# A change to a kernel

A Trainium2 kernel in Tile. Each change is traced through the code before it is run; then its result is given, and at the end why.

## The inputs

From the reference program:

~~~python
D_MODEL = 1024
BATCH = 1
SEQ = 256
DEPTH = 1
MEM_LEN = 256
HD = 64
SB_HEADS = 8
FOX_HEADS = 8
MEM_HEADS = 4
MEM_HD = 128
D_SB = SB_HEADS * HD
D_FOX = FOX_HEADS * HD
D_MEM = MEM_HEADS * MEM_HD
N_BRANCH = 3
D_FF = 4 * D_MODEL
BLOCK_Q = 128
EPS = 1e-6
NEG_INF = -1e30
SPLITS = (D_SB, D_SB, D_SB, D_FOX, D_FOX, D_FOX, FOX_HEADS, D_MEM, N_BRANCH * D_MODEL)
D_IN = sum(SPLITS)
DEPTH_2 = 2
N_A_LAYERS = DEPTH_2 // 2
N_B_LAYERS = DEPTH_2 - N_A_LAYERS
Q_BLOCK = 128
NEG_INF_2 = -1e30
NORM_EPS = 1e-6
NSA_HEADS = 16
NSA_GROUPS = 4
NSA_HPG = NSA_HEADS // NSA_GROUPS
NSA_DH = 64
CMP_BLOCK = 32
CMP_STRIDE = 16
CMP_HIDDEN = 256
SLC_BLOCK = 64
SLC_TOP = 16
WINDOW = 512
FORCE_SCORE = 1e4
NSA_IN_WIDTH = NSA_HEADS * NSA_DH + 6 * NSA_GROUPS * NSA_DH + 3 * NSA_HEADS
MLA_HEADS = 8
QK_NOPE = 128
QK_ROPE = 64
MLA_V = 128
Q_LORA = 384
KV_LORA = 256
ROPE_THETA = 10000.0
FFN_HIDDEN = -(-8 * D_MODEL // (3 * 256)) * 256
_drawn_inputs = setup_inputs
def setup_inputs(seed=0):
    out = dict(first_inputs(seed))
    for name, value in second_inputs(seed + 1).items():
        if name != "x":
            out[name + "_2"] = value
    return out
def setup_inputs(seed=0):
    import zlib
    import numpy as np
    out = dict(_drawn_inputs(seed))
    spreads = {}
    factors = {'g_mix_norm': 4.832,
     'g_mem_norm': 8.0,
     'g_fox_q': 8.0,
     'g_fox_k': 8.0,
     'g_mem_q': 8.0,
     'g_mem_k': 8.0,
     'g_mlp_norm': 2.959,
     'a_attn_norm_2': 7.691,
     'a_q_norm_2': 8.0,
     'a_kcmp_norm_2': 8.0,
     'a_kslc_norm_2': 8.0,
     'a_kwin_norm_2': 8.0,
     'a_cmp_pos_k_2': 8.0,
     'a_cmp_pos_v_2': 8.0,
     'a_cmp_k_b1_2': 8.0,
     'a_cmp_v_b1_2': 38.463,
     'kv_norm_2': 8.0,
     'kv_c_norm_2': 8.0,
     'kv_k_norm_2': 8.0,
     'b_attn_norm_2': 8.0,
     'b_q_a_norm_2': 8.0,
     'b_q_norm_2': 8.0,
     'ffn_norm_2': 4.067}
    for name, (base, spread) in spreads.items():
        noise = np.random.default_rng([zlib.crc32(name.encode()), seed]).standard_normal(out[name].shape)
        drawn = base * np.exp(spread * noise) if base else spread * noise
        out[name] = jnp.asarray(drawn.astype(out[name].dtype))
    for name, factor in factors.items():
        out[name] = (out[name] * factor).astype(out[name].dtype)
    return out
~~~

## The kernel

This version passes the check below. Parts that the changes do not touch are left out, as marked.

~~~python
# ... lines 1 to 5 stand in the diff
from concourse import mybir
from concourse.masks import make_identity
from concourse._compat import with_exitstack
F32 = mybir.dt.float32
F32R = mybir.dt.float32r
BF16 = mybir.dt.bfloat16
I32 = mybir.dt.int32
AF = mybir.ActivationFunctionType
ALU = mybir.AluOpType
AX = mybir.AxisListType
P = 128
T = 256
# ... lines 18 to 23 left out
def _r(a, n=P):
    return np.arange(a, a + n)
def _nsa_heads():
    return [(a, hg, hf, 4 * (2 * a + hf) + hg) for a in range(2) for hg in range(4) for hf in range(2)]
def _plan():
    it = []
# ... lines 30 to 35 stand in the diff
    o = {"sb_q": 0, "sb_k": 512, "sb_v": 1024, "fx_q": 1536, "fx_k": 2048, "fx_v": 2560, "f": 3072, "m_q": 3080,
         "gate": 3592}
    for j in range(4):
        f_tiles(f"m_q{j}", "w_in", 8, _r(o["m_q"] + j * P))
    t_tiles("sb_v", "w_in", 8, _r(o["sb_v"], 512))
    def sb_qk(p):
        f_tiles(f"sb_q{p}", "w_in", 8, _r(o["sb_q"] + p * P))
# ... lines 43 to 50 left out
    fc = np.full(P, -1)
# ... lines 52 to 74 left out
    heads = _nsa_heads()
    gcols = np.array([2560 + h * 3 + br for br in range(3) for (_, _, _, h) in heads])
    qcols = [np.concatenate([_r(h * 64, 64) for (aa, _, _, h) in heads if aa == a]) for a in range(2)]
    t_tiles("a_gk", "a_w_in_2", 8, np.concatenate([_r(1536, 256), gcols]))
    t_tiles("a_q0", "a_w_in_2", 8, qcols[0])
    t_tiles("a_kw", "a_w_in_2", 8, _r(2048, 256))
# ... lines 81 to 90 left out
    rows = [np.concatenate([_r(h * 64, 64) for (aa, g, _, h) in heads if (aa, g) == (a, hg)])
            for a in range(2) for hg in range(4)]
    for m in range(8):
        f_tiles(f"a_out{m}", "a_w_out_2", 8, _r(m * P), rows)
    def ffn(l):
        for m in range(FFN // P):
            f_tiles(f"g{l}{m}", f"ffn_w_gate_up_2@{l}", 8, _r(m * P))
            f_tiles(f"u{l}{m}", f"ffn_w_gate_up_2@{l}", 8, _r(FFN + m * P))
# ... lines 99 to 109 stand in the diff
        t_tiles(f"kn{c}", "kv_w_b_2", 2, np.concatenate([_r(256 * h, P) for h in hs]))
# ... lines 111 to 118 stand in the diff
    units, cur, w = [], [], 0
    for i, itm in enumerate(items):
# ... lines 121 to 128 left out
    for u, (_, n) in enumerate(units):
# ... lines 130 to 136 left out
ITEMS = _plan()
UNITS, CHUNKS = _pack(ITEMS)
WALL = P * sum(w for _, w in CHUNKS)
def _lay_weights(inputs):
    ws = {}
    def get(name):
        if name not in ws:
            base, _, l = name.partition("@")
# ... lines 145 to 151 left out
    for us, w in CHUNKS:
        buf = wall[off:off + P * w].reshape(P, w)
        for u, uo, _ in us:
            for i, o, n in UNITS[u][0]:
                _, name, rows, cols = ITEMS[i]
# ... lines 157 to 177 left out
def _lay_vectors(inputs):
    v = np.zeros((P, NVEC), np.float32)
    for n, w in _VEC:
        dst = v[:, VOFF[n]:VOFF[n] + w]
        if n in ("ffn0", "ffn1"):
            src = np.asarray(inputs["ffn_norm_2"])[int(n[-1])]
        elif n in ("q_nope", "rope_q"):
            src = np.asarray(inputs["b_q_norm_2"]).reshape(-1)
        elif n in ("k_nope", "rope_k"):
            src = np.asarray(inputs["kv_k_norm_2"]).reshape(-1)
        elif n in ("pos_k", "pos_v"):
            src = np.asarray(inputs[f"a_cmp_{n}_2"]).reshape(-1)
        else:
            src = np.asarray(inputs[n]).reshape(-1)
# ... lines 192 to 195 left out
        elif n == "b_forget":
            for q in range(4):
                for i in range(2):
                    dst[32 * q + 4 * i:32 * q + 4 * i + 4, 0] = src[4 * i + q]
        elif src.size == 64:
            dst[:64, 0] = src
            dst[64:, 0] = src
        else:
            dst[:] = src.reshape(w, P).T
    return v
_CST = [("maskTS", 128), ("maskST", 128), ("triN", 128), ("cos", 64), ("sin", 64), ("half", 2), ("blk", 8), ("fox", 9),
        ("flag", 1), ("alb", 896), ("cmpb", 512)]
COFF, _o = {}, 0
for _n, _w in _CST:
    COFF[_n] = _o
    _o += _w
NCST = _o
NC0, NC1 = COFF["cos"], COFF["alb"]
def _constants():
    c = np.zeros((P, NCST), np.float32)
# ... lines 216 to 221 left out
    put("triN", np.where(i[:, None] >= i[None, :], -1.0, 0.0))
    slopes = (np.float32(2.0) ** (-8.0 * np.arange(1, 17, dtype=np.float32) / np.float32(16))).astype(np.float32)
    def parts(v):
        v, out = np.asarray(v, np.float32), []
        for _ in range(3):
            p = (v.view(np.uint32) & np.uint32(0xFFFF0000)).view(np.float32)
            out.append(p)
            v = (v - p).astype(np.float32)
        return out
    alb = np.zeros((P, 896), np.float32)
    cb = np.zeros((P, 2, T), np.float32)
    for n, (a, hg, hf, h) in enumerate(_nsa_heads()):
        r = 32 * hg
        for k, (ps, pt) in enumerate(zip(parts(slopes[h:h + 1]), parts(-slopes[h] * i.astype(np.float32)))):
            o = 128 * (2 * a + hf)
            alb[r + k, o:o + 128], alb[r + k, 512:640], alb[r + k, 640:896] = ps, i, np.arange(T) - 128
            alb[r + 3 + k, o:o + 128], alb[r + 3 + k, 512:896] = pt, 1.0
        for j in range(16):
            for b in range(2):
                tt = i + P * b
                cb[:, b, n * 16 + j] = (-slopes[h] * (tt - (16.0 * j + 15.5))).astype(np.float32)
                cb[(16 * j + 31 > tt) | (j == 15), b, n * 16 + j] = NEG
    put("alb", alb)
    put("cmpb", cb)
    inv = (np.float32(10000.0) ** (-np.arange(0, 64, 2, dtype=np.float32) / np.float32(64))).astype(np.float32)
    t = np.arange(T, dtype=np.float32)
# ... lines 248 to 272 left out
        for u, (its, _) in enumerate(UNITS):
# ... lines 274 to 281 left out
        self.raws, self.tiles = {}, {}
# ... lines 283 to 307 left out
    def next(self, key):
        assert ITEMS[self.pos][0] == key, (ITEMS[self.pos][0], key)
        u, o, n = self.where[self.pos]
        self.pos += 1
        if u + self.ahead >= self.nunit:
            self.split(u + self.ahead)
            self.load(self.unit_chunk[u][0] + self.dma_ahead)
        hi, lo = self.tiles[u]
        return hi[:, o:o + n], lo[:, o:o + n]
class _Order:
    def __init__(self, **free):
        self.now, self.pend, self.free, self.done, self.seq = 0.0, [], dict(free), set(), 0
    def start(self, gen):
        self.pend.append([self.now, None, self.seq, gen])
        self.seq += 1
# ... lines 323 to 331 left out
    def cost(self, c):
        self.now += c
    def _ready(self, p):
        return p[0] <= self.now and (p[1] is None or p[1]())
    def pump(self):
        moved = True
        while moved:
            moved = False
            for p in sorted(self.pend, key=lambda q: q[2]):
                if self._ready(p):
                    moved = True
                    try:
                        y = next(p[3])
                    except StopIteration:
                        self.pend.remove(p)
                        break
                    if callable(y):
                        p[0], p[1] = self.now, y
                    else:
                        p[0], p[1] = self.now + y, None
                    break
# ... lines 353 to 363 left out
def kernel_body(ctx, tc, wall, xT, memT, vec_d, cst_d, out, dbg=None, upto=99):
    nc = tc.nc
    PS = bass.MemoryType.PSUM
    cp = ctx.enter_context(tc.tile_pool(name="cp", bufs=1))
    raw = ctx.enter_context(tc.tile_pool(name="raw", bufs=3))
    hl = ctx.enter_context(tc.tile_pool(name="hl", bufs=4))
    pools = {t: ctx.enter_context(tc.tile_pool(name="ps_" + t, bufs=n, space=PS)) for t, n in (("mm", 3), ("z", 5))}
    xp = ctx.enter_context(tc.tile_pool(name="xp", bufs=4))
    act = ctx.enter_context(tc.tile_pool(name="act", bufs=1))
    wk = ctx.enter_context(tc.tile_pool(name="wk", bufs=2))
# ... lines 374 to 392 stand in the diff
        mm(o, al, bh, stop=stop)
    vec = cp.tile([P, NVEC], F32, tag="vec", name="vec")
    cst = cp.tile([P, NC1 - NC0], F32, tag="cst", name="cst")
    xs = [xp.tile([P, 2, T], F32, tag="x", name=nm("x")) for _ in range(4)]
    def V(n, k=0, w=1):
        return vec[:, VOFF[n] + k:VOFF[n] + k + w]
# ... lines 399 to 408 left out
        nc.scalar.activation(y, y, AF.Exp, scale=-0.5)
# ... lines 410 to 414 left out
    def split_act(dh, dl, src, scale=None):
        if scale is None:
            nc.scalar.activation(dh, src, AF.Copy)
            nc.vector.tensor_sub(dl, src, dh.bitcast(F32))
        else:
            nc.scalar.activation(dh, src, AF.Copy, scale=scale)
            nc.vector.scalar_tensor_tensor(dl, src, scale, dh.bitcast(F32), op0=ALU.mult, op1=ALU.subtract)
    def b2(rb):
        return rb[:, None, :].to_broadcast([P, 2, T])
    def hl_tile(pool, tag, n, bufs=1):
        return (pool.tile([P, n, T], F32R, tag=tag + "h", name=nm(tag + "h"), bufs=bufs),
                pool.tile([P, n, T], F32R, tag=tag + "l", name=nm(tag + "l"), bufs=bufs))
    WP = {}
# ... lines 428 to 437 left out
    def acts(h, l, key):
        return Acts(lambda k: h[:, k, :], lambda k: l[:, k, :], key)
    def col_sums(ps, t):
        for tb in range(2):
# ... lines 442 to 453 left out
    class Norm:
        def __init__(self, gains, cols=True, rows=True):
# ... lines 456 to 513 left out
        def eps(self, tb):
            return self.e[:, tb:tb + 1]
    def norm(gain, pool=None, tag="xg"):
        h = (pool or act).tile([P, 8, T], F32R, tag=tag + "h", name=nm(tag + "h"))
        l = (pool or act).tile([P, 8, T], F32R, tag=tag + "l", name=nm(tag + "l"))
        return (gain, lambda k: h[:, k, :], lambda k: l[:, k, :])
# ... lines 520 to 526 stand in the diff
        return bank("mm")
    def t_group(key, kt, a, n, evac):
        its = []
        for tb in range(2):
            ps = get_bank()
            sl = slice(tb * P, (tb + 1) * P)
            for k in range(kt):
                ah, al = a(k)
                if tb == 0:
                    its.append(S.next(key))
                wh, wl = its[k]
                mm3(ps[:, :n], ah[:, sl], al[:, sl], wh, wl, start=(k == 0), stop=(k == kt - 1))
                E.cost(max(0.33, 3 * n * 0.422e-3))
                if k % 2 and k < kt - 1:
                    E.pump()
            E.start(evac(tb, ps))
            E.pump()
    def f_group(keys, kt, a, evac):
        ps = get_bank()
        pv_ = ps.rearrange("p (a b) -> p a b", a=2)
        for j, key in enumerate(keys):
            for k in range(kt):
                ah, al = a(k)
                wh, wl = S.next(key)
                mm3(pv_[:, j, :], wh, wl, ah, al, start=(k == 0), stop=(k == kt - 1))
                E.cost(0.33)
                if k % 4 == 3 and k < kt - 1:
                    E.pump()
        E.start(evac(pv_))
        E.pump()
    def head_norm(ps, nh, dh, eps, mul=1.0, n=None):
# ... lines 558 to 571 left out
        sl = slice(tb * P, (tb + 1) * P)
        split_act(dh[:, :, sl], dl[:, :, sl], ps[:, :nb * P].rearrange("p (b t) -> p b t", b=nb), gain)
    def normed(key, needs, nh, dh_, eps, dst, gain, mul=1.0, pre=None):
        w = nh * dh_
        def chain(tb, ps):
            yield E.need(*needs)
            if pre is not None:
                pre(tb, ps)
            f = head_norm(ps[:, :w], nh, dh_, eps(tb), mul)
            qn = wk.tile([P, 512], F32, tag="qn", name=nm("qn"), bufs=3)
            head_scale(qn[:, :w], ps[:, :w], f, nh)
            yield 6.0
            to_features(ps, qn, w // P, dst[0], dst[1], tb, gain)
            E.give("mm")
            E.done.add((key, tb))
        return chain
# ... lines 588 to 608 left out
    def v_pairs(tb, src, dst, fac):
        src = src.rearrange("p (a e d) -> p a e d", e=2, d=64)
# ... lines 611 to 622 left out
    def v_tile(pool, tag, n, bufs=1):
        ts = [pool.tile([P, 2, n, 192], F32R, tag=tag + c, name=nm(tag + c), bufs=bufs) for c in "hl"]
        for t in ts:
            nc.gpsimd.memset(t[:, :, :, 64:128].bitcast(F32), 0.0)
        return ts
# ... lines 628 to 655 stand in the diff
    def pv(o, v, pt, start, stop):
        W = pt[0].shape[-1]
# ... lines 658 to 663 stand in the diff
    def mask_ts(z):
        mm(diagonal(z), identb, maskTS, stop=True)
        E.cost(0.12)
    class Out:
# ... lines 668 to 673 left out
                E.give("z")
# ... lines 675 to 681 stand in the diff
                finish(self.o)
# ... lines 683 to 686 left out
    def heads(hs, finish, qf=None):
        out = Out(len(hs))
        for i, h in enumerate(hs):
            E.start(head(out, i, finish, qf, *h))
    def head(out, i, finish, qf, needs, scores, segs, factor, v, vneeds=()):
        yield E.need(*needs)
# ... lines 693 to 706 stand in the diff
        yield E.need(*vneeds)
        yield out.turn(i)
        out.put(i, v, pt, finish)
    def dump(i, xt):
# ... lines 711 to 717 stand in the diff
                if rb is None:
                    nc.vector.tensor_tensor(xs[i], ps, xs[i], op=ALU.add)
                else:
                    t = wk.tile([P, 2, T], F32, tag="tmp", name=nm("rt"))
                    nc.vector.tensor_tensor(t, ps, b2(rb), op=ALU.mult)
                    nc.vector.tensor_tensor(xs[i], t, xs[i], op=ALU.add)
                E.give("mm")
                if nrm is not None:
                    nrm.feed(i, xs[i])
                if last is not None:
                    last(i)
                E.done.add((tag, i))
# ... lines 730 to 738 stand in the diff
    nc.scalar.preload_act_table_set(LN_EXP)
    mems = [A.tile([P, 2, T], F32, tag="gate", name=nm("mem"), bufs=4) for _ in range(4)]
    def load_x(dst, src, k):
        nc.sync.dma_start(dst[k], src[:, 2 * k:2 * k + 2, :])
# ... lines 743 to 753 left out
    ident = cp.tile([P, P], F32, tag="ident", name="ident")
# ... lines 755 to 765 left out
    identb = cp.tile([P, P], BF16, tag="identb", name="identb")
    nc.vector.tensor_copy(identb, ident)
    onesN = cp.tile([P, P], F32R, tag="onesN", name="onesN")
# ... lines 769 to 781 left out
    maskTS = cp.tile([P, 2, P], BF16, tag="maskTS", name="maskTS")
    nc.vector.tensor_copy(maskTS, masks[:, None, COFF["maskTS"]:COFF["maskTS"] + 128].to_broadcast([P, 2, P]))
    maskST = cp.tile([P, 2, P], BF16, tag="maskST", name="maskST")
    nc.vector.tensor_copy(maskST, masks[:, None, COFF["maskST"]:COFF["maskST"] + 128].to_broadcast([P, 2, P]))
    triN = cp.tile([P, P], F32R, tag="triN", name="triN")
    nc.vector.tensor_copy(triN, masks[:, COFF["triN"]:COFF["triN"] + 128])
    xa = Nx.acts[0]
# ... lines 789 to 799 left out
    def mem_head(h):
        def scores(z):
            for tb, a, b in FULL:
                sl = slice(tb * P, (tb + 1) * P)
                mm3(z[:, a:b], mq[0][:, h, sl], mq[1][:, h, sl], mk[0][:, h, :], mk[1][:, h, :], start=(tb == 0),
                    stop=(tb == 1))
                E.cost(0.33)
# ... lines 807 to 813 left out
    def pair_v(v, a, e):
        c = slice(64 * e, 64 * e + 128)
        return lambda sb: (v[0][:, sb, a, c], v[1][:, sb, a, c])
    def sb_head(qk, p, e, ob):
        qh, ql = qk
        W = 384
        yield E.need(("sqk", p))
        yield E.has("z")
# ... lines 822 to 830 stand in the diff
        zw = z[:, :W]
        a = wtile("p", F32, W, 4)
        nc.scalar.activation(a, zw, AF.Abs)
        nc.scalar.activation(a, a, AF.Exp, scale=-1.0)
        nc.scalar.activation(a, a, AF.Ln, bias=1.0)
        s = wtile("p", F32, W, 4)
        nc.vector.scalar_tensor_tensor(s, zw, 0.0, a, op0=ALU.max, op1=ALU.add)
# ... lines 838 to 847 stand in the diff
        E.take("pt")
        w = wtile("p", F32, W, 4)
        nc.scalar.activation(w, zw, AF.Exp)
        ob.take(e, z)
        wh, wl = wtile("pth", F32R, W, 3), wtile("ptl", F32R, W, 3)
        split_act(wh, wl, w)
# ... lines 854 to 882 left out
        nc.scalar.activation(fa, f0, AF.Abs, bias=V("b_forget"))
        nc.scalar.activation(fa, fa, AF.Exp, scale=-1.0)
        nc.scalar.activation(fa, fa, AF.Ln, bias=1.0)
        nc.vector.tensor_scalar(f0, f0, V("b_forget"), 0.0, op0=ALU.add, op1=ALU.min)
        nc.vector.tensor_sub(f0, f0, fa)
        row = wk.tile([P, 512], F32, tag="sq", name="row")[:, :T]
        nc.gpsimd.memset(row, 1.0)
        Fc = wtile("p", F32, T, 4)
        nc.vector.tensor_tensor_scan(Fc, row, f0, 0.0, op0=ALU.mult, op1=ALU.add)
# ... lines 892 to 904 left out
    fq, fk = hl_tile(A, "q1", 4), hl_tile(A, "k1", 4)
# ... lines 906 to 919 left out
        def scores(z):
            for tb, a0, a1 in CAUSAL:
                sl = slice(tb * P, (tb + 1) * P)
                n = a1 - a0
                mm3(z[:, a0:a1], fq[0][b, p, sl], fq[1][b, p, sl], fk[0][b, p, 0:n], fk[1][b, p, 0:n], start=(tb == 0))
                mm(z[:, a0:a1], fx[0][r, h // 4, sl], fx[1][r, 0:n])
            mask_ts(z)
            E.cost(0.87)
# ... lines 928 to 930 left out
        heads([fox_head(p, e) for e in range(2)], finish_o(1, p, "O1"))
# ... lines 932 to 952 left out
    def branch(dp, i):
        def chain(ps):
# ... lines 955 to 961 left out
            if i == 2:
# ... lines 963 to 965 left out
                sl = slice(2 * (dp % 2), 2 * (dp % 2) + 2)
# ... lines 967 to 982 left out
    with tc.tile_pool(name="U", bufs=1) as U:
        us = {}
        def up(m):
            def chain(ps):
# ... lines 987 to 996 left out
                E.done.update([("u1", 2 * m), ("u1", 2 * m + 1)])
            f_group([f"up{2 * m + j}" for j in range(2)], 8, Nf.acts[0], chain)
        for m in range(16):
            up(m)
        Na = Norm([norm("a_attn_norm_2")])
        residual("down", 32, Acts(lambda k: us[k // 2][0][:, k % 2, :], lambda k: us[k // 2][1][:, k % 2, :], "u1"), Na)
# ... lines 1003 to 1012 stand in the diff
    cmpb = A.tile([P, 512], F32, tag="cmpb", name="cmpb")
    nc.gpsimd.dma_start(cmpb, cst_d[:, NC1 + 896:])
    albR = A.tile([P, 896], BF16, tag="albR", name="albR")
    nc.vector.tensor_copy(albR, alf)
# ... lines 1017 to 1023 stand in the diff
        nc.vector.tensor_scalar(nrs, Na.col(tb), -1.0, None, op0=ALU.mult)
        g = sm.tile([P, 48], F32, tag="ge", name=nm("ge"))
        nc.scalar.activation(g, ps[:, 256:304], AF.Exp, scale=nrs)
        nc.vector.tensor_scalar(g, g, 1.0, None, op0=ALU.add)
# ... lines 1028 to 1053 stand in the diff
            E.take("z")
# ... lines 1055 to 1092 stand in the diff
            kc = A.tile([P, 2, T], F32, tag="kc", name=nm("kc"))
            nc.vector.tensor_tensor(kc, ps, b2(Na.r), op=ALU.mult)
# ... lines 1095 to 1114 left out
    def hidden(n):
# ... lines 1116 to 1118 left out
        for k in range(16):
            wh, wl = S.next(f"c_{n}1")
            sl = slice(60 * k, 60 * k + P)
# ... lines 1122 to 1193 left out
        vb = A.tile([P, 2, 8, 64], F32, tag="aOl", name="vb")
# ... lines 1195 to 1198 left out
        vbt = [A.tile([P, 2, 4, 128], F32R, tag=g, name=nm("vb")) for g in ("bh", "bl")]
# ... lines 1200 to 1204 left out
    def cmp_probs():
# ... lines 1206 to 1211 left out
        for tb in range(2):
            sl = slice(tb * P, (tb + 1) * P)
# ... lines 1214 to 1219 left out
        pc = wk.tile([P, 512], F32, tag="qn", name="pc", bufs=3)
        nc.vector.tensor_tensor(pc, zc, cmpb, op=ALU.add)
        pcv = pc.rearrange("p (h j) -> p h j", j=16)
        cm = sm.tile([P, 32], F32, tag="cm", name="cm")
        nc.vector.tensor_reduce(cm, pcv, axis=AX.X, op=ALU.max)
# ... lines 1225 to 1227 left out
        nc.vector.tensor_reduce(cs, pcv, axis=AX.X, op=ALU.add)
# ... lines 1229 to 1233 left out
        for tb in range(2):
            for a in range(2):
                nc.tensor.transpose(zc[:, a * 256 + tb * P:a * 256 + (tb + 1) * P],
                                    pc[:, tb * 256 + a * P:tb * 256 + (a + 1) * P], ident)
                E.cost(0.11)
        pct = [A.tile([P, 2, T], F32R, tag=g, name=nm("pc")) for g in ("kc", "pcl")]
        split_act(pct[0], pct[1], zc.rearrange("p (a t) -> p a t", a=2))
        E.give("mm")
        cmpd["p"] = pct
# ... lines 1243 to 1258 stand in the diff
    if upto < 3:
        return xs
    def swiglu(l, n_in, nrm, last=None):
        with tc.tile_pool(name=f"G{l}", bufs=1) as U:
            us = {}
            r_ = (n_in.id, "r")
            def gate_up(m):
                def chain(ps):
# ... lines 1267 to 1269 left out
                    last = nc.scalar.activation(t[:, T:], t[:, :T], AF.Silu)
# ... lines 1271 to 1286 left out
    b3 = ctx.enter_context(ExitStack())
    A = b3.enter_context(tc.tile_pool(name="A3o", bufs=1))
    kv_parts = norm("kv_norm_2", pool=A, tag="bO")
    def layer_b_norm():
        return Norm([kv_parts, norm("b_attn_norm_2")], rows=False)
    Nb = swiglu(0, Ng, layer_b_norm)
# ... lines 1293 to 1299 stand in the diff
    def latent(keys, a, gain, width, tag):
        n = len(keys)
        h, l = hl_tile(A, tag, n)
        f = act.tile([P, 2], F32, tag="latf", name=nm("latf"), bufs=2)
        v = act.tile([P, 2], F32, tag="latv", name=nm("latv"), bufs=2)
        sqs = [None]
        def evac(js):
            def chain(ps):
                sq = wk.tile([P, 2, T], F32, tag="sq", name=nm("sql"))
                for i, j in enumerate(js):
                    split_act(h[:, j, :], l[:, j, :], ps[:, i, :], V(gain, j))
                    E.done.add((tag, j))
                nc.scalar.activation(sq[:, :len(js), :], ps[:, :len(js), :], AF.Square)
                sqs[0] = add_squares(sqs[0], sq, len(js))
                E.give("mm")
                if js[-1] == n - 1:
                    E.start(stats())
                return
                yield
            return chain
        def stats():
            yield 2.0
            yield E.need(cb)
            yield E.has("mm")
            E.take("mm")
            cs = col_sums(bank("mm"), sqs[0])
            nc.vector.scalar_tensor_tensor(v, cs, 1.0 / width, Nb.e, op0=ALU.mult, op1=ALU.add)
            E.give("mm")
            rsqrt(v, [P, 2], out=f)
            E.done.add((tag, "f"))
        for j0 in range(0, n, 2):
            js = list(range(j0, min(j0 + 2, n)))
            f_group([keys[j] for j in js], 8, a, evac(js))
        return acts(h, l, tag), f, v
# ... lines 1334 to 1346 left out
    def rope(dst, src, n, tb, nh):
# ... lines 1348 to 1350 left out
        s4 = src.rearrange("p h (e f) -> p h e f", e=2)
        for e in range(2):
            nc.vector.tensor_tensor(Bv[:, :, e, :], s4[:, :, 1 - e, :],
                                    tbl[:, tb, e, None, :].to_broadcast([P, nh, 32]), op=ALU.mult)
# ... lines 1355 to 1361 stand in the diff
    ek = A.tile([P, 2], F32, tag="ek", name="ek")
    def key_rope(ps):
        kt = wk.tile([P, 512], F32, tag="qn", name="kt", bufs=3)
        nc.scalar.activation(kt[:, :T], ps[:, 0, :], AF.Copy)
        yield 1.0
        yield E.need(cb)
        for tb in range(2):
            nc.tensor.transpose(ps[:, 0, tb * P:(tb + 1) * P], kt[:, tb * P:(tb + 1) * P], ident)
            E.cost(0.11)
        for tb in range(2):
# ... lines 1372 to 1376 left out
        for tb in range(2):
            rope(per[:, tb:tb + 1, :], pe[:, tb:tb + 1, :], "k", tb, 1)
        yield E.need(("ckv", "f"))
        nc.vector.tensor_scalar(pes, pes, 1.0 / 192, EPS, op0=ALU.mult, op1=ALU.add)
        nc.vector.tensor_tensor(ek, pes, vc, op=ALU.mult)
        for tb in range(2):
            nc.vector.tensor_scalar(per[:, tb, :], per[:, tb, :], fc[:, tb:tb + 1], vc[:, tb:tb + 1], op0=ALU.mult,
# ... lines 1384 to 1390 stand in the diff
    bv = [A.tile([P, 2, 8, P], F32R, tag=g, name=g) for g in ("bvh", "bvl")]
    ropes = [act.tile([P, 2, 4, T], F32R, tag=g, name=nm("rope")) for g in ("xgh", "xgl")]
# ... lines 1393 to 1435 left out
    bO = hl_tile(Ao, "bO", 8)
    def mla_head(h):
        b = slice(64 * (h % 2), 64 * (h % 2) + 64)
        r, c = h // 2, h // 4
        def scores(z):
            for tb, a0, a1 in CAUSAL:
                sl = slice(tb * P, (tb + 1) * P)
                n = a1 - a0
                mm3(z[:, a0:a1], bq[0][:, h, sl], bq[1][:, h, sl], bk[0][:, h, 0:n], bk[1][:, h, 0:n], start=(tb == 0))
                mm3(z[:, a0:a1], qr[0][b, r, sl], qr[1][b, r, sl], kr[0][b, r, 0:n], kr[1][b, r, 0:n])
            mask_ts(z)
            E.cost(1.3)
        def finish(o):
            split_act(bO[0][:, h, :], bO[1][:, h, :], o[:, :T])
            E.done.add(("bO", h))
        needs = [(f"bk{c}", 0), (f"bk{c}", 1), ("qr", 0), ("qr", 1), ("bq", h)]
        heads([(needs, scores, CAUSAL, None, lambda sb: (bv[0][:, sb, h, :], bv[1][:, sb, h, :]),
                [(f"bv{c}", 0), (f"bv{c}", 1)])], finish, lambda: rq[:, :, h])
    for c in range(2):
        t_group(f"kn{c}", 2, ck, 512, k_chain(c))
# ... lines 1456 to 1467 stand in the diff
        return xs
    swiglu(1, Ns, None, lambda i: nc.sync.dma_start(out[:, 2 * i:2 * i + 2, :], xs[i]))
# ... lines 1470 to 1489 left out
~~~

## The check

Each version is built for the chip and then run in the instruction-level simulator with its race detector on. The run must end, and the outputs must be finite and agree with the reference within bounds. A version can fail by a data race, a semaphore race, a deadlock, NaN or inf, wrong values, a read of memory that it has not written, or a refusal by the build. The simulator fills memory that was never written with NaN and refuses most reads of bytes that still belong to an earlier tile. Tile gives a tile its slot at its first write; tiles of one tag take their slots in the order in which the code first writes them, while other ready work may be reordered; a deadlock over slots is found when the kernel is built.

## Change 1, to the kernel above

~~~diff
--- before.py
+++ after.py
@@ -1,5 +1,5 @@
 import math
-from contextlib import ExitStack
+from contextlib import ExitStack, contextmanager, nullcontext
 import numpy as np
 import concourse.bass as bass
 import concourse.tile as tile
@@ -30,6 +30,9 @@
     def f_tiles(key, w, kt, cols, rows=None):
         for k in range(kt):
             it.append((key, w, _r(k * P) if rows is None else rows[k], cols))
+    def out_tiles(key, w, rows, early):
+        it.extend((f"{key}{m}", w, rows[k], _r(m * P)) for k in range(early) for m in range(8))
+        it.extend((f"{key}{m}", w, rows[k], _r(m * P)) for m in range(8) for k in range(early, 8))
     t_tiles = f_tiles
     t_tiles("mem_k", "w_mem_kv", 8, _r(0, 512))
     t_tiles("mem_v", "w_mem_kv", 8, _r(512, 512))
@@ -99,11 +102,11 @@
         for m in range(8):
             f_tiles(f"d{l}{m}", f"ffn_w_down_2@{l}", FFN // P, _r(m * P))
     ffn(0)
+    for j in range(3):
+        f_tiles(f"qa{j}", "b_w_q_a_2", 8, _r(j * P))
+    f_tiles("kpe", "kv_w_a_2", 8, np.concatenate([_r(256, 64), np.full(64, -1)]))
     for j in range(2):
         f_tiles(f"ckv{j}", "kv_w_a_2", 8, _r(j * P))
-    f_tiles("kpe", "kv_w_a_2", 8, np.concatenate([_r(256, 64), np.full(64, -1)]))
-    for j in range(3):
-        f_tiles(f"qa{j}", "b_w_q_a_2", 8, _r(j * P))
     t_tiles("qr", "b_w_q_b_2", 3, np.concatenate([_r(192 * h + P, 64) for h in range(8)]))
     for c in range(2):
         hs = range(4 * c, 4 * c + 4)
@@ -111,8 +114,7 @@
         for h in hs:
             f_tiles(f"qn{h}", "b_w_q_b_2", 3, _r(192 * h))
         t_tiles(f"vv{c}", "kv_w_b_2", 2, np.concatenate([_r(256 * h + P, P) for h in hs]))
-    for m in range(8):
-        f_tiles(f"b_out{m}", "b_w_out_2", 8, _r(m * P))
+    out_tiles("b_out", "b_w_out_2", [_r(k * P) for k in range(8)], 6)
     ffn(1)
     return it
 def _pack(items):
@@ -374,19 +376,30 @@
     sm = ctx.enter_context(tc.tile_pool(name="sm", bufs=2))
     S = _Stream(nc, raw, hl, wall, 2, 3)
     E = _Order(mm=3, z=5, p=4, pt=3)
-    E.wide = False
+    NB = (4, 4, 4)
+    M_, Z_ = "mm", "z"
+    CYCLES = {3: (M_,), 4: (M_, M_, M_, Z_), 5: (M_, Z_, M_, Z_, M_), 6: (M_, Z_)}
+    E.cycle = CYCLES[3]
     uid = [0]
     def nm(s):
         uid[0] += 1
         return f"{s}_{uid[0]}"
     turn = [0]
     def bank(tag):
-        if tag == "mm" and E.wide:
+        if tag == "mm":
             turn[0] += 1
-            tag = ("z", "mm")[turn[0] % 2]
+            tag = E.cycle[turn[0] % len(E.cycle)]
         return pools[tag].tile([P, 512], F32, tag=tag, name=nm(tag))
+    tail = {}
     def mm(o, l, r, start=False, stop=False):
-        nc.tensor.matmul(o, l, r, start=start, stop=stop, skip_group_check=True)
+        tail["last"] = nc.tensor.matmul(o, l, r, start=start, stop=stop, skip_group_check=True)
+    def transpose(o, a):
+        tail["last"] = nc.tensor.transpose(o, a, ident)
+    @contextmanager
+    def in_turn(kind):
+        with tc.issue_after(tail[kind].ins) if kind in tail else nullcontext():
+            yield
+        tail[kind] = tail["last"]
     def mm3(o, ah, al, bh, bl, start=False, stop=False):
         mm(o, ah, bh, start=start)
         mm(o, ah, bl)
@@ -520,7 +533,7 @@
     def banks(mm):
         E.until(lambda: E.free["z"] + E.free["mm"] == 8)
         E.free["mm"], E.free["z"] = mm, 8 - mm
-        E.wide = mm > 3
+        E.cycle = CYCLES[mm]
     def get_bank():
         E.until(E.has("mm"))
         E.take("mm")
@@ -628,28 +641,38 @@
     CAUSAL = ((0, 0, 128), (1, 128, 384))
     FULL = ((0, 0, 256), (1, 256, 512))
     def softmax(z, segs, factor=None, qf=None):
-        W = segs[1][2]
-        mx = sm.tile([P, 2], F32, tag="mx", name=nm("mx"), bufs=4)
-        su = sm.tile([P, 2], F32, tag="su", name=nm("su"), bufs=4)
+        n, W = len(segs), segs[-1][2]
+        w = W // n if all(b - a == W // n for _, a, b in segs) else 0
+        mx = sm.tile([P, 4], F32, tag="mx", name=nm("mx"), bufs=4)[:, :n]
+        su = sm.tile([P, 4], F32, tag="su", name=nm("su"), bufs=4)[:, :n]
         p = wtile("p", F32, W, 4)
-        for tb, a, b in segs:
-            nc.vector.tensor_reduce(mx[:, tb:tb + 1], z[:, a:b], axis=AX.X, op=ALU.max, negate=True)
+        if w:
+            nc.vector.tensor_reduce(mx, z.rearrange("p (n w) -> p n w", w=w), axis=AX.X, op=ALU.max, negate=True)
+        else:
+            for i, a, b in segs:
+                nc.vector.tensor_reduce(mx[:, i:i + 1], z[:, a:b], axis=AX.X, op=ALU.max, negate=True)
         if qf is not None:
             nc.vector.tensor_tensor(mx, mx, qf, op=ALU.mult)
-        for tb, a, b in segs:
-            nc.scalar.activation(p[:, a:b], z[:, a:b], AF.Exp, bias=mx[:, tb:tb + 1], accum_out=su[:, tb:tb + 1],
-                                 scale=1.0 if qf is None else qf[:, tb:tb + 1])
-        r = sm.tile([P, 2], F32, tag="ri", name=nm("ri"), bufs=4)
+        for i, a, b in segs:
+            nc.scalar.activation(p[:, a:b], z[:, a:b], AF.Exp, bias=mx[:, i:i + 1], accum_out=su[:, i:i + 1],
+                                 scale=1.0 if qf is None else qf[:, i:i + 1])
+        r = sm.tile([P, 4], F32, tag="ri", name=nm("ri"), bufs=4)[:, :n]
         nc.vector.reciprocal(r, su)
         if factor is not None:
-            nc.vector.tensor_tensor(r, r, factor, op=ALU.mult)
-        for tb, a, b in segs:
-            nc.vector.tensor_scalar(p[:, a:b], p[:, a:b], r[:, tb:tb + 1], None, op0=ALU.mult)
+            rf = r.rearrange("p (h b) -> p h b", b=2) if n == 4 else r
+            nc.vector.tensor_tensor(rf, rf, factor, op=ALU.mult)
+        if n == 4:
+            pn = p.rearrange("p (n w) -> p n w", w=w)
+            nc.vector.tensor_tensor(pn, pn, r[:, :, None].to_broadcast([P, n, w]), op=ALU.mult)
+        else:
+            for i, a, b in segs:
+                nc.vector.tensor_scalar(p[:, a:b], p[:, a:b], r[:, i:i + 1], None, op0=ALU.mult)
         return p
     def p_transposed(p, z, W):
-        for a, b in ((0, 0), (1, 1), (2, 2)) if W == 384 else ((0, 0), (2, 1), (1, 2), (3, 3)):
-            nc.tensor.transpose(z[:, b * P:(b + 1) * P], p[:, a * P:(a + 1) * P], ident)
-            E.cost(0.11)
+        with in_turn("transpose"):
+            for a, b in ((0, 0), (1, 1), (2, 2)) if W == 384 else ((0, 0), (2, 1), (1, 2), (3, 3)):
+                transpose(z[:, b * P:(b + 1) * P], p[:, a * P:(a + 1) * P])
+                E.cost(0.11)
         hi, lo = wtile("pth", F32R, W, 3), wtile("ptl", F32R, W, 3)
         split_act(hi, lo, z[:, :W])
         return hi, lo
@@ -658,6 +681,13 @@
         n = W - T
         mm3(o[:, 0:T], *v(0), pt[0][:, 0:T], pt[1][:, 0:T], start=start)
         mm3(o[:, T - n:T], *v(1), pt[0][:, T:W], pt[1][:, T:W], stop=stop)
+        E.cost(0.66)
+    def pv_rows(o, tb, v, pt, start, stop):
+        rows = o.rearrange("p (h t) -> p h t", h=2)[:, :, tb * P:(tb + 1) * P]
+        for i in range(2):
+            sl = slice(T * i, T * i + T)
+            mm3(rows, *v(i), *[t[:, sl].rearrange("p (h t) -> p h t", h=2) for t in pt], start=start and i == 0,
+                stop=stop and i == 1)
         E.cost(0.66)
     def diagonal(z):
         return z[:, 0:384].rearrange("p (b c) -> p b c", c=P)[:, 0:3:2, :]
@@ -675,7 +705,11 @@
         def turn(self, i):
             return E.need((self, i - 1)) if i else E.need()
         def put(self, i, v, pt, finish):
-            pv(self.o, v, pt, i == 0, i == self.n - 1)
+            with in_turn("pv"):
+                if callable(v):
+                    pv(self.o, v, pt, i == 0, i == self.n - 1)
+                else:
+                    pv_rows(self.o, *v, pt, i == 0, i == self.n - 1)
             E.give("pt")
             E.done.add((self, i))
             if i == self.n - 1:
@@ -693,14 +727,15 @@
         yield E.has("z")
         E.take("z")
         z = bank("z")
-        scores(z)
+        with in_turn("scores"):
+            scores(z)
         yield E.has("p")
         E.take("p")
         p = softmax(z, segs, factor() if factor else None, qf() if qf else None)
         yield 3.6
         yield E.has("pt")
         E.take("pt")
-        pt = p_transposed(p, z, segs[1][2])
+        pt = p_transposed(p, z, segs[-1][2])
         out.take(i, z)
         E.give("p")
         yield 1.5
@@ -711,7 +746,10 @@
         if dbg is not None:
             for k in range(4):
                 nc.gpsimd.dma_start(dbg[i][:, 2 * k:2 * k + 2, :], xt[k])
-    def residual(keys, kt, a, nrm, rb=None, last=None):
+    def product(o, key, ak, start, stop):
+        mm3(o, *S.next(key), *ak, start=start, stop=stop)
+        E.cost(0.33)
+    def residual(keys, kt, a, nrm, rb=None, last=None, early=0):
         tag = nm("res")
         def evac(i):
             def chain(ps):
@@ -730,9 +768,24 @@
                 return
                 yield
             return chain
-        for i in range(4):
-            f_group([f"{keys}{2 * i + j}" for j in range(2)], kt, a, evac(i))
+        if early:
+            ps = [get_bank().rearrange("p (a b) -> p a b", a=2) for _ in range(4)]
+            for k in range(kt):
+                for m in range(8) if k < early else ():
+                    product(ps[m // 2][:, m % 2, :], f"{keys}{m}", a(k), k == 0, False)
+                E.pump()
+            for m in range(8):
+                for k in range(early, kt):
+                    product(ps[m // 2][:, m % 2, :], f"{keys}{m}", a(k), False, k == kt - 1)
+                if m % 2:
+                    E.start(evac(m // 2)(ps[m // 2]))
+                E.pump()
+            banks(6)
+        else:
+            for i in range(4):
+                f_group([f"{keys}{2 * i + j}" for j in range(2)], kt, a, evac(i))
         E.until(E.need(*[(tag, i) for i in range(4)]))
+    banks(NB[0])
     b1 = ctx.enter_context(ExitStack())
     A = b1.enter_context(tc.tile_pool(name="A", bufs=1))
     WP["p"] = (b1.enter_context(tc.tile_pool(name="wp1", bufs=2)), 512)
@@ -822,9 +875,10 @@
         E.take("z")
         z = bank("z")
         b = slice(64 * e, 64 * e + 64)
-        mm3(z[:, 0:256], qh[b, 1, 0:128], ql[b, 1, 0:128], qh[b, 0, :], ql[b, 0, :], start=True)
-        mm3(z[:, 256:384], qh[b, 1, 128:256], ql[b, 1, 128:256], qh[b, 0, 128:256], ql[b, 0, 128:256])
-        mm(diagonal(z), identb, maskST, stop=True)
+        with in_turn("scores"):
+            mm3(z[:, 0:256], qh[b, 1, 0:128], ql[b, 1, 0:128], qh[b, 0, :], ql[b, 0, :], start=True)
+            mm3(z[:, 256:384], qh[b, 1, 128:256], ql[b, 1, 128:256], qh[b, 0, 128:256], ql[b, 0, 128:256])
+            mm(diagonal(z), identb, maskST, stop=True)
         E.cost(0.8)
         yield E.has("pt")
         E.take("pt")
@@ -838,10 +892,11 @@
         sh, sl = wtile("pth", F32R, W, 3), wtile("ptl", F32R, W, 3)
         split_act(sh, sl, s)
         yield 4.2
-        for t in (sh, sl):
-            mm(z[:, 0:256], triN, t[:, 0:256])
-            mm(z[:, 128:256], onesN, t[:, 256:384])
-            mm(z[:, 256:384], triN, t[:, 256:384], stop=(t is sl))
+        with in_turn("transpose"):
+            for t in (sh, sl):
+                mm(z[:, 0:256], triN, t[:, 0:256])
+                mm(z[:, 128:256], onesN, t[:, 256:384])
+                mm(z[:, 256:384], triN, t[:, 256:384], stop=(t is sl))
         E.cost(0.65)
         E.give("pt")
         yield E.has("pt")
@@ -1003,10 +1058,10 @@
     dump(1, xs)
     if upto < 2:
         return xs
-    banks(3)
+    banks(NB[1])
     b2s = ctx.enter_context(ExitStack())
     A = b2s.enter_context(tc.tile_pool(name="A2", bufs=1))
-    WP["p"] = (b2s.enter_context(tc.tile_pool(name="wp2", bufs=2)), 384)
+    WP["p"] = (b2s.enter_context(tc.tile_pool(name="wp2", bufs=2)), 512)
     alf = A.tile([P, 8, T], F32, tag="aOf", name="alf")
     alf = alf.rearrange("p a b -> p (a b)")[:, 0:896]
     nc.gpsimd.dma_start(alf, cst_d[:, NC1:NC1 + 896])
@@ -1017,7 +1072,8 @@
     ca, ra = (Na.id, "c"), (Na.id, "r")
     xa = Na.acts[0]
     sg = A.tile([P, 3, 16, 2], F32, tag="sg", name="sg")
-    kS = {n: hl_tile(A, "k" + n, 2) for n in ("slc", "win")}
+    kS = hl_tile(A, "kS", 4)
+    kS = [t.rearrange("p (a b) t -> p a b t", a=2) for t in kS]
     vS = {n: v_tile(A, "v" + n, 2) for n in ("slc", "win")}
     def head_gates(tb, ps):
         nrs = sm.tile([P, 1], F32, tag="nrs", name=nm("nrs"))
@@ -1028,26 +1084,32 @@
         nc.vector.reciprocal(sg[:, :, :, tb], g.rearrange("p (b h) -> p b h", b=3))
         if tb == 0:
             nc.vector.tensor_scalar(sg[:, 0, :, 0], sg[:, 0, :, 0], C("flag"), None, op0=ALU.mult)
-    t_group("a_gk", 8, xa, 304, normed("kslc", [ca], 4, 64, Na.eps, kS["slc"], V("a_kslc_norm_2"), pre=head_gates))
+    t_group("a_gk", 8, xa, 304, normed("kslc", [ca], 4, 64, Na.eps, [t[:, :, 0] for t in kS], V("a_kslc_norm_2"), pre=head_gates))
     aq = [hl_tile(A, f"aq{a}", 4) for a in range(2)]
     def a_q(a):
         t_group(f"a_q{a}", 8, xa, 512, normed(f"aq{a}", [ca], 8, 64, Na.eps, aq[a], V("a_q_norm_2"), 0.125))
     a_q(0)
-    t_group("a_kw", 8, xa, 256, normed("kwin", [ca], 4, 64, Na.eps, kS["win"], V("a_kwin_norm_2")))
+    t_group("a_kw", 8, xa, 256, normed("kwin", [ca], 4, 64, Na.eps, [t[:, :, 1] for t in kS], V("a_kwin_norm_2")))
     t_group("a_v", 8, xa, 512, values("av", Na, [vS["slc"], vS["win"]]))
     aOf = A.tile([P, 8, T], F32, tag="aOf", name="aOf")
     aO = []
     cmpd = {}
-    def nsa_pair(a, hg):
+    QUARTERS = ((0, 0, 128), (1, 128, 256), (2, 256, 384), (3, 384, 512))
+    def nsa_heads(a, g):
         q = aq[a]
-        r = slice(32 * hg, 32 * hg + 32)
-        i = 4 * a + hg
+        i = 4 * a + 2 * g
+        pair = slice(i, i + 2)
         def compressed(o, start):
             vb, pc = cmpd["v"], cmpd["p"]
-            mm3(o[:, :T], vb[0][:, a, hg, :], vb[1][:, a, hg, :], pc[0][:, a, :], pc[1][:, a, :], start=start, stop=True)
-            E.cost(0.33)
+            for j in range(2):
+                mm3(o[:, j * T:(j + 1) * T], vb[0][:, a, 2 * g + j, :], vb[1][:, a, 2 * g + j, :], pc[0][:, a, :],
+                    pc[1][:, a, :], start=start and j == 0, stop=(j == 1))
+                E.cost(0.33)
             if not aO:
                 aO.extend(hl_tile(A, "aO", 8))
+        def done(src):
+            split_act(aO[0][:, pair, :], aO[1][:, pair, :], src.rearrange("p (h t) -> p h t", h=2))
+            E.done.update([("aO", i), ("aO", i + 1)])
         def later():
             yield E.need("cv", "cp")
             yield E.has("z")
@@ -1055,38 +1117,52 @@
             o = bank("z")
             compressed(o, True)
             t = wk.tile([P, 512], F32, tag="tmp", name=nm("ot"))
-            nc.vector.tensor_tensor(t[:, :T], aOf[:, i, :], o[:, :T], op=ALU.add)
+            nc.vector.tensor_tensor(t, aOf[:, pair, :].rearrange("p h t -> p (h t)"), o, op=ALU.add)
             E.give("z")
-            split_act(aO[0][:, i, :], aO[1][:, i, :], t[:, :T])
-            E.done.add(("aO", i))
+            done(t)
         def finish(o):
             if E.need("cv", "cp")():
                 compressed(o, False)
-                split_act(aO[0][:, i, :], aO[1][:, i, :], o[:, :T])
-                E.done.add(("aO", i))
+                done(o)
             else:
-                nc.scalar.activation(aOf[:, i, :], o[:, :T], AF.Copy)
+                nc.scalar.activation(aOf[:, pair, :].rearrange("p h t -> p (h t)"), o, AF.Copy)
                 E.start(later())
-        def one(br, e):
-            name = ("slc", "win")[br - 1]
-            k_, v_ = kS[name], vS[name]
+        def one(unit, e):
             b = slice(64 * e, 64 * e + 64)
-            gi = a * 8 + hg * 2 + e
+            h = 128 * (2 * a + e)
+            gi = a * 8 + 4 * g + e
             def scores(z):
-                for tb, a0, a1 in CAUSAL:
-                    sl = slice(tb * P, (tb + 1) * P)
-                    n = a1 - a0
-                    mm3(z[:, a0:a1], q[0][b, hg, sl], q[1][b, hg, sl], k_[0][b, a, 0:n], k_[1][b, a, 0:n],
-                        start=(tb == 0))
-                h = 128 * (2 * a + e)
-                mm(z[:, 0:384], albR[r, h:h + 128], albR[r, 512:896])
-                mask_ts(z)
-                E.cost(0.82)
-            needs = [(n, tb) for n in ("k" + name, f"aq{a}") for tb in range(2)]
-            return needs, scores, CAUSAL, lambda: sg[:, br, gi, :], pair_v(v_, a, e), [("av", 0), ("av", 1)]
-        heads([one(br, e) for br in (1, 2) for e in range(2)], finish)
-    for hg in range(4):
-        nsa_pair(0, hg)
+                for j in range(2):
+                    hg = 2 * g + j
+                    r = slice(32 * hg, 32 * hg + 32)
+                    zj = z[:, j * T:(j + 1) * T]
+                    if unit == 2:
+                        zj = zj.rearrange("p (b s) -> p b s", b=2)
+                        k, sl, al = [t[b, a, :, 0:P] for t in kS], slice(0, P), albR[r, None, 512:640].to_broadcast([32, 2, P])
+                    else:
+                        k, sl, al = [t[b, a, unit, :] for t in kS], slice(P, T), albR[r, 640:896]
+                    mm3(zj, q[0][b, hg, sl], q[1][b, hg, sl], *k, start=(j == 0))
+                    mm(zj, albR[r, h:h + 128], al)
+                if unit == 2:
+                    mm(z.rearrange("p (c s) -> p c s", c=4), identb, maskTS[:, 0:1, :].to_broadcast([P, 4, P]), stop=True)
+                else:
+                    mm(z.rearrange("p (c s) -> p c s", c=4)[:, 1::2, :], identb, maskTS, stop=True)
+                E.cost(1.0)
+            def factor():
+                if unit == 2:
+                    return sg[:, 1:3, gi:gi + 3:2, 0].rearrange("p b h -> p h b")
+                return sg[:, 1 + unit, gi:gi + 3:2, 1]
+            def v(i):
+                c = slice(64 * e, 64 * e + 128)
+                name, sb = (("slc", "win")[i], 0) if unit == 2 else (("slc", "win")[unit], i)
+                return [t[:, sb, a, c] for t in vS[name]]
+            names = ("kslc", "kwin") if unit == 2 else (("kslc", "kwin")[unit],)
+            needs = [(n, tb) for n in names + (f"aq{a}",) for tb in range(2)]
+            return needs, scores, QUARTERS if unit == 2 else FULL, factor, (0 if unit == 2 else 1, v), [("av", 0), ("av", 1)]
+        heads([one(unit, e) for e in range(2) for unit in ORDER], finish)
+    ORDER = (0, 1, 2)
+    for g in range(2):
+        nsa_heads(0, g)
     def cmp_rows(n):
         def chain(ps):
             yield E.need(ra)
@@ -1243,16 +1319,16 @@
         E.done.add("cp")
     cmp_rows("k")
     a_q(1)
-    for hg in range(4):
-        nsa_pair(1, hg)
+    for g in range(2):
+        nsa_heads(1, g)
     hidden("k")
     cmp_rows("v")
     E.start(cmp_keys(second("k")))
     hidden("v")
     E.start(cmp_probs())
     E.start(cmp_values(second("v")))
+    Ng = Norm([norm("ffn0")], cols=False)
     banks(6)
-    Ng = Norm([norm("ffn0")], cols=False)
     residual("a_out", 8, Acts(lambda k: aO[0][:, k, :], lambda k: aO[1][:, k, :], "aO"), Ng)
     b2s.close()
     dump(2, xs)
@@ -1293,7 +1369,7 @@
     dump(3, xs)
     if upto < 4:
         return xs
-    banks(3)
+    banks(6)
     Ao, A = A, b3.enter_context(tc.tile_pool(name="A3", bufs=1))
     WP["p"] = (b3.enter_context(tc.tile_pool(name="wp3", bufs=2)), 384)
     cb = (Nb.id, "c")
@@ -1355,7 +1431,7 @@
         taf = ta[:, tb].rearrange("p e f -> p (e f)")
         nc.vector.tensor_tensor(dst, src, taf[:, None, :].to_broadcast([P, nh, 64]), op=ALU.mult)
         nc.gpsimd.tensor_tensor(dst, dst, B[:, :nh * 64].rearrange("p (h c) -> p h c", h=nh), op=ALU.add)
-    ck, fc, vc = latent(["ckv0", "ckv1"], Nb.acts[0], "kv_c_norm_2", 256, "ckv")
+    qc, fq, vq = latent(["qa0", "qa1", "qa2"], Nb.acts[1], "b_q_a_norm_2", 384, "qc")
     pe = A.tile([P, 2, 64], F32, tag="pe", name="pe")
     pes = A.tile([P, 2], F32, tag="pes", name="pes")
     per = A.tile([P, 2, 64], F32, tag="per", name="per")
@@ -1384,7 +1460,7 @@
                                     op1=ALU.mult)
         E.done.add("pe")
     f_group(["kpe"], 8, Nb.acts[0], key_rope)
-    qc, fq, vq = latent(["qa0", "qa1", "qa2"], Nb.acts[1], "b_q_a_norm_2", 384, "qc")
+    ck, fc, vc = latent(["ckv0", "ckv1"], Nb.acts[0], "kv_c_norm_2", 256, "ckv")
     bk, bq = hl_tile(A, "bk", 8), hl_tile(A, "bq", 8)
     rq = A.tile([P, 2, 8], F32, tag="rq", name="rq")
     eq = A.tile([P, 2, 8], F32, tag="eq", name="eq")
@@ -1456,12 +1532,13 @@
         for j in range(4 * c, 4 * c + 4, 2):
             queries([f"qn{j + i}" for i in range(2)], 3, qc, bq, j, V("q_nope"), rq, 192,
                     lambda j=j: ([("eq", 0), ("eq", 1)], lambda: eq[:, :, j:j + 2]), 192.0 ** -0.5, "bq")
+        if c == 0:
+            banks(NB[2])
         t_group(f"vv{c}", 2, ck, 512, v_chain(c))
         for h in range(4 * c, 4 * c + 4):
             mla_head(h)
-    banks(6)
     Ns = Norm([norm("ffn1")], cols=False)
-    residual("b_out", 8, acts(bO[0], bO[1], "bO"), Ns)
+    residual("b_out", 8, acts(bO[0], bO[1], "bO"), Ns, early=6)
     b3.close()
     dump(4, xs)
     if upto < 5:
~~~

### Trace

1. Hunks in order.
- Imports: `contextmanager`, `nullcontext`.
- `out_tiles`; `qa`, `kpe`, `ckv` reordered; `b_out` weights in an early part (k < 6) and a late part.
- `E.cycle`/`CYCLES` replace `E.wide`; bank tags "mm" (3 slots) and "z" (5).
- `tail`, `transpose`, `in_turn`: issue edges on TensorE.
- `softmax`: two or four segments; `mx`, `su`, `ri` tiles [P,4].
- `pv_rows`, `Out.put`: second product shape.
- `product`, `residual(early=)`: four PSUM banks open together.
- `banks(NB[..])`: 4 general and 4 z banks.
- `sb_head`: `in_turn` wrappers.
- NSA: `wp2` width 512, merged `kS`, `nsa_heads` with units 0, 1, 2, paired `compressed`/`done`.
- `Ng` before `banks(6)`; layer B starts at `banks(6)`; latents reordered; `residual("b_out", ..., early=6)`.

2. Weight order. `out_tiles` emits, for k = 0..5, m = 0..7, then for m = 0..7, k = 6, 7. `residual` asks in the same order: `for m in range(8) if k < early else ()` parses as a choice of iterables, so k = 6, 7 ask for nothing in the first loop; the second loop runs m, then `range(early, kt)`. `next` asserts the key, and each tile's rows are `rows[k]` and columns `_r(m * P)`. The reordered `qa0..2`, `kpe`, `ckv0..1` match the calls `latent(["qa0"...])`, `f_group(["kpe"]...)`, `latent(["ckv0"...])`. Agreement is complete.

3. Does `key_rope` read `fc`, `vc` before they are bound? It does `yield E.need(("ckv", "f"))` first. That mark is set in `stats`, which begins with `yield 2.0`; the last `E.pump()` of `f_group` adds no cost, so `stats` cannot finish before `latent` returns and binds the names. Closed by `yield 2.0`.

4. NSA scores. Unit 2: `zj` is [P,2,128], `k` is `t[b, a, :, 0:P]` [64,2,128], and the alibi operand is broadcast to [32,2,128]; shapes agree. For j = 0 the start clears the bank's bits; j = 1 has `start=(j == 0)` False, so it overwrites its clear columns 256:512 and then adds. Units 0 and 1 use queries P..T, 256 keys and `albR[r, 640:896]`, whose position row is `np.arange(T) - 128`, right for the second query block. Masks: unit 2 covers all four chunks; units 0 and 1 cover chunks 1 and 3 (`[:, 1::2, :]`), the diagonal ones. Correct.

5. NSA softmax and product. Unit 2: n = 4, w = 128, segments (h0 slc, h0 win, h1 slc, h1 win). `factor` rearranges to `p h b`, matching `r` viewed as `p (h b)`; the largest `gi` is 8+4+1 = 13 and reads 13, 15 of 16. For W = 512, `p_transposed` sends chunk 2 to 1 and 1 to 2, giving h0 slc, h1 slc, h0 win, h1 win. `pv_rows` takes T·0 for i = 0 with `v(0)` = slc and T·1 with win. For units 0 and 1 the same swap groups by key block, and `v(i)` takes `sb = i`. No mismatch.

6. Output bits there. The first head in turn is unit 0 with `tb` = 1: `start and i == 0` clears the bank once; later writes have no start and overwrite clear columns or add. `compressed(o, True)` starts only at j = 0. `compressed(o, False)` adds onto every column, since the tb = 0 and tb = 1 rows were written by all three units. This keeps one start per shared bank.

7. Issue edges. Each `in_turn` points back to an earlier instruction traced on TensorE, so the edges alone follow code order and form no cycle. The slot demand of `CYCLES[4]` over four consecutive takes is three "mm" and one "z", within 3 and 5. Out-of-order returns could make a fifth take meet a busy slot; whether that closes a cycle depends on scheduling and left-out chains. It stays possible, not shown.

8. The early residual. `banks(NB[2])` gives 4 general banks; `ps = [get_bank()... for _ in range(4)]` takes all of them once earlier holders give theirs back. Heads use the remaining 4 z counts, so waiting for `a(k)` inside the first loop needs no general bank from the printed head code. `banks(6)` comes after the last evac is started. The operands are legal: `product` forwards weights, then activations, as `f_group` does.

9. Which bits do its matmuls clear? Each `ps` tile is [P,512] F32, 2048 bytes, one whole bank; m = 0 writes columns 0:256 and m = 1 writes 256:512 of the same bank. The call is `product(ps[m // 2][:, m % 2, :], ..., k == 0, False)`. By hand:
- k = 0, m = 0: `mm(o, ah, bh, start=True)` clears the bank and writes 0:256; the two further products add. Columns 0:256 hold head 0's contribution.
- k = 0, m = 1: `start=True` again, same bank, all four quadrants. The Trainium skill's PSUM page says the starting matmul clears written-bits over the whole 2 KiB bank on the quadrants it writes, leaving the data. The bits of 0:256 are now clear.
- k = 1, m = 0: `start=False`; bits clear, so the `ah, bh` product overwrites columns 0:256. Head 0's sum is lost. The other two products of k = 1 add.
- k = 3, m = 0: bits set, adds normally. k = 1, m = 1: bits set, adds onto k = 0, so odd m is complete.
- The last trip for an even m, m = 6, k = 7: adds; the bank holds k = 1..7 for columns 0:256.

10. Could order or a group check rescue this? Matmuls complete in program order on TensorE, and each reads its own weights in the traced sequence. If the scheduler kept m = 0's group ahead of m = 1's start, nothing would be lost, but tiles of one tag are first written in code order, and the weight stream supplies every k = 0 tile before the k = 1 tiles through four `hl` slots, so k = 1..7 for m = 0 cannot all precede m = 1's start. `skip_group_check=True` disables the group check. `f_group` was safe with the same start rule because its j = 0 group finished all k before j = 1 started. The loss therefore holds.

11. Size of the error. For m = 0, 2, 4, 6, half the features of the last attention projection lack head 0 (one of eight). `evac` adds this to `xs`, which reaches `out` both directly and through the final FFN. Values stay finite, as the overwrite leaves real sums.

12. Space: `wp2` grows by 10 slots × 128 × 4 = 5 KiB per partition; the total cannot be formed because pools are left out.

13. Weighing. The lost k = 0 partial sums in even output tiles occur on every schedule consistent with the weight stream, and raise no error. Slot deadlock and space overflow are only possible. The forecast is finite, wrong outputs, from the second `start` in a shared bank.

Verdict before the run: it gives wrong values (chance of passing: 4 in 100).

### Result

The version failed with a data race.

~~~text
PsumBankConflict: PSUM bank conflict (core 0): PE WRITE(z_502_5957) and the earlier PE WRITE(z_502_5957) both use PSUM bank 5, partitions 0-31, and nothing orders them: the earlier instruction is PE instruction #3822 and engine PE is only synchronized with PE instructions through #3771. PSUM collision: two Tensor Engine matmuls from different row tiles (stationary operands at SBUF partitions 0 and 32, tiling mode 32x128) write the same PSUM bank quadrant (partitions 0-127 and 0-127) without ordering. The PE array runs different row tiles of one tiling mode concurrently; on trn2 this is NRT error 1004 (PSUM_COLLISION) at 4 or more fp32 columns per matmul and silently wrong sums at 1-2 columns.
Prior Instruction I-5961 :  PE Matmult out=[dt.float32@z_502_5957_set:[[512, 128], [1, 256]]] in=[dt.bfloat16@albR_5515_set+640:[[896, 32], [1, 256]], dt.bfloat16@albR_5515_set:[[896, 32], [1, 128]]] start_tensor_calc=False stop_tensor_calc=False tile_size=(32, 128) tile_position=(0, 0) ldweights=False 
Current Instruction I-5965 :  PE Matmult out=[dt.float32@z_502_5957_set+256:[[512, 128], [1, 256]]] in=[dt.bfloat16@albR_5515_set+29312:[[896, 32], [1, 256]], dt.bfloat16@albR_5515_set+28672:[[896, 32], [1, 128]]] start_tensor_calc=False stop_tensor_calc=False tile_size=(32, 128) tile_position=(32, 0) ldweights=False 
~~~

## Trying a fix

The message names two alibi matmuls into bank 5: prior I-5961 writes columns 0:256 from `albR` partition 0, current I-5965 columns 256:512 from partition 32. Both have tile 32x128; TensorE is synchronized only through #3771, before #3822. In `scores` of `nsa_heads`, j = 0 and j = 1 share `z`, but `r = slice(32 * hg, 32 * hg + 32)` changes row tile. Queue order does not separate those; the old head used one `hg` per bank. One row tile can serve both. Swapping the layout's indices, group by (a, half) and columns by `hg`, supplies it without a wait or another bank. Unit 2 and the second group have the slip too. Separately, step 9's second start in `residual` loses k = 0 sums and needs an even-m condition.

~~~diff
--- before.py
+++ after.py
@@ -234,7 +234,7 @@
     cb = np.zeros((P, 2, T), np.float32)
     for n, (a, hg, hf, h) in enumerate(_nsa_heads()):
-        r = 32 * hg
+        r = 32 * (2 * a + hf)
         for k, (ps, pt) in enumerate(zip(parts(slopes[h:h + 1]), parts(-slopes[h] * i.astype(np.float32)))):
-            o = 128 * (2 * a + hf)
+            o = 128 * hg
             alb[r + k, o:o + 128], alb[r + k, 512:640], alb[r + k, 640:896] = ps, i, np.arange(T) - 128
             alb[r + 3 + k, o:o + 128], alb[r + 3 + k, 512:896] = pt, 1.0
@@ -773,5 +773,5 @@
             for k in range(kt):
                 for m in range(8) if k < early else ():
-                    product(ps[m // 2][:, m % 2, :], f"{keys}{m}", a(k), k == 0, False)
+                    product(ps[m // 2][:, m % 2, :], f"{keys}{m}", a(k), k == 0 and m % 2 == 0, False)
                 E.pump()
             for m in range(8):
@@ -1130,10 +1130,10 @@
         def one(unit, e):
             b = slice(64 * e, 64 * e + 64)
-            h = 128 * (2 * a + e)
+            r = slice(32 * (2 * a + e), 32 * (2 * a + e) + 32)
             gi = a * 8 + 4 * g + e
             def scores(z):
                 for j in range(2):
                     hg = 2 * g + j
-                    r = slice(32 * hg, 32 * hg + 32)
+                    h = 128 * hg
                     zj = z[:, j * T:(j + 1) * T]
                     if unit == 2:
~~~

Both alibi products of a bank now use partitions 32 * (2a + e), one row tile, so queue order suffices. The layout still has four groups of four 128-column blocks, with the same position rows in each group, so size and values hold. In `residual`, one start clears each bank and odd m overwrites clear columns. The remaining risk is a left-out reader of `albR` or a fault that the race hid; both seem less likely than a pass. Chance of passing: 83 in 100.

The patched version passed the check.

The pass confirms that one row tile for the alibi products of each score bank, together with the single start in `residual`, satisfies the check; the layout repair and the start repair were not tested apart, and the patched version was not run on a chip. The patch cures the fault. It adds no wait and keeps two heads per bank and the early residual. The printed code shows no further place.

## Why change 1 failed

Different row tiles of one tiling mode must not write one bank × quadrant without ordering, and disjoint columns do not help. The rule comes from the message and the Trainium skill's PSUM page. The earlier kernel put one `hg`, so one 32-row bias matmul, in each score bank.

The page measures error 1004 at four or more columns. Whether these two overlap on a chip with three other matmuls between them is not run, so harm there is unsettled.

The trace in hindsight. Step 4 went wrong. It quoted `albR[r, 640:896]`, checked shapes, written-bits and masks, and ended "Correct." It never computed `r`, although with `g` = 0 the two values of `j` give rows 0-31 and 32-63. That arithmetic, with the row-tile rule, shows the conflict before the run.

Step 10's "Matmuls complete in program order" serves its 128-row products, but its `hl` slot argument depends on how many tiles a unit holds, which is not printed.

Step 9's second `start` in a shared bank holds up as a reading of the bit rule, but the failing run stopped earlier and does not show it. The patched version does not have it: `k == 0 and m % 2 == 0`. Step 13 forecast finite, wrong outputs and named no race. The run ended in the race, since the NSA heads come before `b_out`.

To carry over. When a change puts several matmuls that use fewer than 128 rows into one PSUM bank, compute the start partition of each one's SBUF operands: two products at different row tiles of one tiling mode into one bank × quadrant need an ordering that queue order does not give.
